# Widening the 16- and 40-row matmul operands of the attention and delta-rule heads to 72 rows, with the padding that this needs

A Trainium2 kernel in raw Bass, reviewed for correctness before it was run.

## The reference

~~~python
import math
import jax
import jax.numpy as jnp
from jax import lax
import numpy as np
D_MODEL = 2048
BATCH = 1
SEQ = 256
DEPTH = 2
N_META = 16
CHUNK = 64
Q_BLOCK = 128
NORM_EPS = 1e-6
A_HEADS = 8
A_HEAD_DIM = 128
A_Q_RANK = 512
A_KV_RANK = 256
IDX_HEADS = 16
IDX_DIM = 64
TOPK_MAX = 256
TOPK_FRAC = 4
B_HEADS = 8
B_HEAD_DIM = 128
CONV_K = 4
C_HEADS = 8
C_QK_DIM = 256
C_V_DIM = 512
ROT_BASE = 10000.0
D_FF = -(-8 * D_MODEL // (3 * 256)) * 256
A_WIDTH = A_HEADS * A_HEAD_DIM
B_WIDTH = B_HEADS * B_HEAD_DIM
HY_IN_SIZES = (A_Q_RANK, A_KV_RANK, IDX_DIM, IDX_HEADS, 3 * B_WIDTH, B_WIDTH, B_HEADS, B_HEADS)
HY_IN_COLS = sum(HY_IN_SIZES)
C_QK_WIDTH = C_HEADS * C_QK_DIM
C_V_WIDTH = C_HEADS * C_V_DIM
RET_IN_SIZES = (C_QK_WIDTH, C_QK_WIDTH, C_V_WIDTH, C_V_WIDTH)
RET_IN_COLS = sum(RET_IN_SIZES)
N_EVEN = (DEPTH + 1) // 2
N_ODD = DEPTH // 2
kernel_name = 'hybrid_dsa_gdn_retention_trunk'
def _split(x, sizes):
    out, start = [], 0
    for s in sizes:
        out.append(x[..., start:start + s])
        start += s
    return out
def _rms(x):
    xf = x.astype(jnp.float32)
    return xf * lax.rsqrt(jnp.mean(xf * xf, axis=-1, keepdims=True) + NORM_EPS)
def rmsnorm(x, gain):
    return (_rms(x) * gain.astype(jnp.float32)).astype(x.dtype)
def l2norm(x):
    xf = x.astype(jnp.float32)
    return (xf * lax.rsqrt(jnp.sum(xf * xf, axis=-1, keepdims=True) + NORM_EPS)).astype(x.dtype)
def _to_chunks(a):
    front = (-N_META) % CHUNK
    a = jnp.pad(a, [(0, 0), (front, 0)] + [(0, 0)] * (a.ndim - 2))
    b, tp = a.shape[:2]
    a = a.reshape((b, tp // CHUNK, CHUNK) + a.shape[2:])
    return jnp.moveaxis(a, 3, 1)
def _from_chunks(a, t):
    b, h, n, c, d = a.shape
    a = a.reshape(b, h, n * c, d)[:, :, n * c - t:]
    return jnp.moveaxis(a, 1, 2)
def _causal_conv(x, w):
    c = x.shape[-1]
    return lax.conv_general_dilated(
        x, w.reshape(CONV_K, 1, c).astype(x.dtype), window_strides=(1,),
        padding=[(CONV_K - 1, 0)], dimension_numbers=('NWC', 'WIO', 'NWC'),
        feature_group_count=c)
def _rotate_pairs(x, pos):
    d = x.shape[-1]
    inv = 1.0 / (ROT_BASE ** jnp.linspace(0.0, 1.0, d // 2, dtype=jnp.float32))
    ang = pos.astype(jnp.float32)[:, None] * inv[None, :]
    cos, sin = jnp.cos(ang)[:, None, :], jnp.sin(ang)[:, None, :]
    x1 = x[..., 0::2].astype(jnp.float32)
    x2 = x[..., 1::2].astype(jnp.float32)
    y = jnp.stack([x1 * cos - x2 * sin, x1 * sin + x2 * cos], axis=-1)
    return y.reshape(x.shape).astype(x.dtype)
def dsa_attention(c_q, c_kv, k_idx_raw, w_idx_raw, q_norm, w_uq, w_qidx, kv_norm, w_ukv,
                  kidx_norm, n_ctx):
    b, t, _ = c_q.shape
    cq = rmsnorm(c_q, q_norm)
    q = (cq @ w_uq).reshape(b, t, A_HEADS, A_HEAD_DIM)
    q_idx = (cq @ w_qidx).reshape(b, t, IDX_HEADS, IDX_DIM)
    kv = (rmsnorm(c_kv, kv_norm) @ w_ukv).reshape(b, t, A_HEADS, 2 * A_HEAD_DIM)
    k, v = kv[..., :A_HEAD_DIM], kv[..., A_HEAD_DIM:]
    k_idx = rmsnorm(k_idx_raw, kidx_norm).astype(jnp.float32)
    w_idx = w_idx_raw.astype(jnp.float32) * (IDX_HEADS * IDX_DIM) ** -0.5
    top_k = min(TOPK_MAX, n_ctx // TOPK_FRAC)
    scale = A_HEAD_DIM ** -0.5
    n_blk = -(-t // Q_BLOCK)
    pad = n_blk * Q_BLOCK - t
    key_pos = jnp.arange(t)
    def blocks(a):
        a = jnp.pad(a, [(0, 0), (0, pad)] + [(0, 0)] * (a.ndim - 2))
        return jnp.moveaxis(a.reshape((b, n_blk, Q_BLOCK) + a.shape[2:]), 1, 0)
    def one_block(args):
        blk, q_b, qi_b, wi_b = args
        q_pos = blk * Q_BLOCK + jnp.arange(Q_BLOCK)
        causal = key_pos[None, :] <= q_pos[:, None]
        dots = jax.nn.relu(jnp.einsum('bqhd,bsd->bqhs', qi_b.astype(jnp.float32), k_idx))
        score = jnp.einsum('bqh,bqhs->bqs', wi_b, dots)
        score = jnp.where(causal[None], score, -jnp.inf)
        _, sel = lax.top_k(score, top_k)
        valid = sel <= q_pos[None, :, None]
        k_sel = jax.vmap(lambda kk, ii: kk[ii])(k, sel)
        v_sel = jax.vmap(lambda vv, ii: vv[ii])(v, sel)
        logits = jnp.einsum('bqhd,bqkhd->bqhk', q_b, k_sel).astype(jnp.float32) * scale
        logits = jnp.where(valid[:, :, None, :], logits, -jnp.inf)
        p = jax.nn.softmax(logits, axis=-1).astype(v.dtype)
        return jnp.einsum('bqhk,bqkhd->bqhd', p, v_sel)
    out = lax.map(one_block, (jnp.arange(n_blk), blocks(q), blocks(q_idx), blocks(w_idx)))
    out = jnp.moveaxis(out, 0, 1).reshape(b, n_blk * Q_BLOCK, A_WIDTH)
    return out[:, :t]
def _chunk_gated_delta(q, k, v, beta, g):
    f32 = jnp.float32
    t = q.shape[1]
    qc, kc, vc = (_to_chunks(a.astype(f32)) for a in (q, k, v))
    bc = _to_chunks(beta[..., None])[..., 0]
    gcum = jnp.cumsum(_to_chunks(g[..., None])[..., 0], axis=-1)
    lower = jnp.tril(jnp.ones((CHUNK, CHUNK), bool))
    strict = jnp.tril(jnp.ones((CHUNK, CHUNK), bool), -1)
    decay = jnp.exp(jnp.where(lower, gcum[..., :, None] - gcum[..., None, :], -jnp.inf))
    kb = kc * bc[..., None]
    a_mat = jnp.where(strict, jnp.einsum('bhnid,bhnjd->bhnij', kb, kc) * decay, 0.0)
    eye = jnp.eye(CHUNK, dtype=f32)
    t_mat = lax.linalg.triangular_solve(eye + a_mat, jnp.broadcast_to(eye, a_mat.shape),
                                        left_side=True, lower=True, unit_diagonal=True)
    u = t_mat @ (vc * bc[..., None])
    w = t_mat @ (kb * jnp.exp(gcum)[..., None])
    qk = jnp.einsum('bhnid,bhnjd->bhnij', qc, kc) * decay
    qg = qc * jnp.exp(gcum)[..., None]
    kd = kc * jnp.exp(gcum[..., -1:] - gcum)[..., None]
    g_last = jnp.exp(gcum[..., -1])
    def step(state, xs):
        u_i, w_i, qg_i, qk_i, kd_i, gl_i = xs
        v_new = u_i - w_i @ state
        o_i = qg_i @ state + qk_i @ v_new
        state = state * gl_i[..., None, None] + jnp.swapaxes(kd_i, -1, -2) @ v_new
        return state, o_i
    b, h = qc.shape[:2]
    state0 = jnp.zeros((b, h, B_HEAD_DIM, B_HEAD_DIM), f32)
    xs = tuple(jnp.moveaxis(a, 2, 0) for a in (u, w, qg, qk, kd, g_last))
    _, o = lax.scan(step, state0, xs)
    return _from_chunks(jnp.moveaxis(o, 0, 2), t)
def gated_deltanet(qkv, z, beta_raw, a_raw, conv_w, a_log, dt_bias, o_norm):
    b, t, _ = qkv.shape
    f32 = jnp.float32
    qkv = jax.nn.silu(_causal_conv(qkv, conv_w))
    q, k, v = _split(qkv, (B_WIDTH, B_WIDTH, B_WIDTH))
    shp = (b, t, B_HEADS, B_HEAD_DIM)
    q = l2norm(q.reshape(shp)) * B_HEAD_DIM ** -0.5
    k = l2norm(k.reshape(shp))
    v = v.reshape(shp)
    beta = jax.nn.sigmoid(beta_raw.astype(f32))
    g = -jnp.exp(a_log.astype(f32)) * jax.nn.softplus(a_raw.astype(f32) + dt_bias.astype(f32))
    o = _chunk_gated_delta(q, k, v, beta, g)
    o = rmsnorm(o, o_norm) * jax.nn.silu(z.reshape(shp).astype(f32))
    return o.reshape(b, t, B_WIDTH).astype(qkv.dtype)
def _chunk_retention(q, k, v):
    f32 = jnp.float32
    t = q.shape[1]
    qc, kc, vc = (_to_chunks(a.astype(f32)) for a in (q, k, v))
    log_gamma = jnp.log(1.0 - 2.0 ** (-5.0 - jnp.arange(C_HEADS, dtype=f32)))
    pos = jnp.arange(CHUNK, dtype=f32)
    rel = pos[:, None] - pos[None, :]
    dmask = jnp.where(rel >= 0, jnp.exp(jnp.maximum(rel, 0.0)[None] * log_gamma[:, None, None]), 0.0)
    scores = jnp.einsum('bhnid,bhnjd->bhnij', qc, kc) * dmask[None, :, None]
    o_intra = scores @ vc
    q_decay = jnp.exp((pos + 1.0)[None, :] * log_gamma[:, None])
    k_decay = jnp.exp((CHUNK - 1.0 - pos)[None, :] * log_gamma[:, None])
    chunk_decay = jnp.exp(CHUNK * log_gamma)
    qd = qc * q_decay[None, :, None, :, None]
    kd = kc * k_decay[None, :, None, :, None]
    def step(r, xs):
        qd_i, kd_i, v_i = xs
        o_i = qd_i @ r
        r = r * chunk_decay[None, :, None, None] + jnp.swapaxes(kd_i, -1, -2) @ v_i
        return r, o_i
    b, h = qc.shape[:2]
    r0 = jnp.zeros((b, h, C_QK_DIM, C_V_DIM), f32)
    _, o_inter = lax.scan(step, r0, tuple(jnp.moveaxis(a, 2, 0) for a in (qd, kd, vc)))
    return _from_chunks(o_intra + jnp.moveaxis(o_inter, 0, 2), t)
def hybrid_mixer(h, w_in, q_norm, w_uq, w_qidx, kv_norm, w_ukv, kidx_norm,
                 conv_w, a_log, dt_bias, o_norm, w_out, n_ctx):
    c_q, c_kv, k_idx, w_idx, qkv, z, beta_raw, a_raw = _split(h @ w_in, HY_IN_SIZES)
    o_a = dsa_attention(c_q, c_kv, k_idx, w_idx, q_norm, w_uq, w_qidx, kv_norm, w_ukv,
                        kidx_norm, n_ctx)
    o_b = gated_deltanet(qkv, z, beta_raw, a_raw, conv_w, a_log, dt_bias, o_norm)
    return jnp.concatenate([o_a, o_b], axis=-1) @ w_out
def retention_mixer(h, w_in, w_out):
    b, t, _ = h.shape
    q, k, v, gate = _split(h @ w_in, RET_IN_SIZES)
    pos = jnp.arange(t)
    q = _rotate_pairs(q.reshape(b, t, C_HEADS, C_QK_DIM), pos)
    k = _rotate_pairs(k.reshape(b, t, C_HEADS, C_QK_DIM), pos) * C_QK_DIM ** -0.5
    o = _chunk_retention(q, k, v.reshape(b, t, C_HEADS, C_V_DIM))
    o = _rms(o).astype(h.dtype).reshape(b, t, C_V_WIDTH)
    return (jax.nn.silu(gate) * o) @ w_out
def swiglu(h, w_gate, w_up, w_down):
    return (jax.nn.silu(h @ w_gate) * (h @ w_up)) @ w_down
def setup_inputs(seed: int = 0) -> dict:
    key = jax.random.key(seed)
    keys = iter(jax.random.split(key, 32))
    f32 = jnp.float32
    def normal(shape, scale):
        return jax.random.normal(next(keys), shape, f32) * scale
    def gain(shape):
        return 1.0 + normal(shape, 0.02)
    ne, no = N_EVEN, N_ODD
    a_log = jnp.log(jax.random.uniform(next(keys), (ne, B_HEADS), f32, 1.0, 16.0))
    dt = jnp.exp(jax.random.uniform(next(keys), (ne, B_HEADS), f32,
                                    math.log(1e-3), math.log(1e-1)))
    return {
        'x': normal((BATCH, SEQ, D_MODEL), 1.0),
        'meta_tokens': normal((N_META, D_MODEL), 1.0),
        'mix_norm_pre': gain((DEPTH, D_MODEL)),
        'mix_norm_post': gain((DEPTH, D_MODEL)),
        'ffn_norm_pre': gain((DEPTH, D_MODEL)),
        'ffn_norm_post': gain((DEPTH, D_MODEL)),
        'hy_w_in': normal((ne, D_MODEL, HY_IN_COLS), D_MODEL ** -0.5),
        'dsa_q_norm': gain((ne, A_Q_RANK)),
        'dsa_w_uq': normal((ne, A_Q_RANK, A_WIDTH), A_Q_RANK ** -0.5),
        'dsa_w_qidx': normal((ne, A_Q_RANK, IDX_HEADS * IDX_DIM), A_Q_RANK ** -0.5),
        'dsa_kv_norm': gain((ne, A_KV_RANK)),
        'dsa_w_ukv': normal((ne, A_KV_RANK, 2 * A_WIDTH), A_KV_RANK ** -0.5),
        'dsa_kidx_norm': gain((ne, IDX_DIM)),
        'gdn_conv_w': normal((ne, CONV_K, 3 * B_WIDTH), CONV_K ** -0.5),
        'gdn_a_log': a_log,
        'gdn_dt_bias': dt + jnp.log(-jnp.expm1(-dt)),
        'gdn_o_norm': gain((ne, B_HEAD_DIM)),
        'hy_w_out': normal((ne, A_WIDTH + B_WIDTH, D_MODEL), (A_WIDTH + B_WIDTH) ** -0.5),
        'ret_w_in': normal((no, D_MODEL, RET_IN_COLS), D_MODEL ** -0.5),
        'ret_w_out': normal((no, C_V_WIDTH, D_MODEL), C_V_WIDTH ** -0.5),
        'ffn_w_gate': normal((DEPTH, D_MODEL, D_FF), D_MODEL ** -0.5),
        'ffn_w_up': normal((DEPTH, D_MODEL, D_FF), D_MODEL ** -0.5),
        'ffn_w_down': normal((DEPTH, D_FF, D_MODEL), D_FF ** -0.5),
    }
def reference(x, meta_tokens, mix_norm_pre, mix_norm_post, ffn_norm_pre, ffn_norm_post,
              hy_w_in, dsa_q_norm, dsa_w_uq, dsa_w_qidx, dsa_kv_norm, dsa_w_ukv, dsa_kidx_norm,
              gdn_conv_w, gdn_a_log, gdn_dt_bias, gdn_o_norm, hy_w_out,
              ret_w_in, ret_w_out, ffn_w_gate, ffn_w_up, ffn_w_down):
    b, seq, _ = x.shape
    meta = jnp.broadcast_to(meta_tokens[None].astype(x.dtype), (b, N_META, D_MODEL))
    h = jnp.concatenate([meta, x], axis=1)
    for layer in range(DEPTH):
        i = layer // 2
        u = rmsnorm(h, mix_norm_pre[layer])
        if layer % 2 == 0:
            u = hybrid_mixer(u, hy_w_in[i], dsa_q_norm[i], dsa_w_uq[i], dsa_w_qidx[i],
                             dsa_kv_norm[i], dsa_w_ukv[i], dsa_kidx_norm[i], gdn_conv_w[i],
                             gdn_a_log[i], gdn_dt_bias[i], gdn_o_norm[i], hy_w_out[i], seq)
        else:
            u = retention_mixer(u, ret_w_in[i], ret_w_out[i])
        h = h + rmsnorm(u, mix_norm_post[layer])
        u = swiglu(rmsnorm(h, ffn_norm_pre[layer]), ffn_w_gate[layer], ffn_w_up[layer],
                   ffn_w_down[layer])
        h = h + rmsnorm(u, ffn_norm_post[layer])
    return h[:, N_META:]
_drawn_inputs = setup_inputs
def setup_inputs(seed=0):
    import zlib
    import numpy as np
    out = dict(_drawn_inputs(seed))
    spreads = {}
    factors = {'ffn_norm_post': 2.968, 'dsa_kv_norm': 4.69, 'gdn_o_norm': 8.0}
    for name, (base, spread) in spreads.items():
        noise = np.random.default_rng([zlib.crc32(name.encode()), seed]).standard_normal(out[name].shape)
        drawn = base * np.exp(spread * noise) if base else spread * noise
        out[name] = jnp.asarray(drawn.astype(out[name].dtype))
    for name, factor in factors.items():
        out[name] = (out[name] * factor).astype(out[name].dtype)
    return out
~~~

## The kernel before

This version passed the check below.

Parts that the change does not touch are left out, as marked.

~~~python
from contextlib import ExitStack
import numpy as np
import concourse.bass as bass
from concourse import mybir
F32 = mybir.dt.float32
F32R = mybir.dt.float32r
ACT = mybir.ActivationFunctionType
ALU = mybir.AluOpType
AX = mybir.AxisListType
P = 128
D = 2048
META = 16
SEQ = 256
T = META + SEQ
KC = D // P
DFF = 5632
HEADS = 8
EPS = 1e-6
BLK = [(0, 128), (128, 128), (256, 16)]
ROW = [(0, 128), (128, 256), (384, 272)]
ROWS_W = 656
TOPK = 64
IDX_HEADS = 16
IDX_DIM = 64
CH = 91
NCH = 3
LP = CH * NCH
LEVELS = 7
WHOLE = 5
HALF = DFF // P // 2
SUB = HALF // 2
TROW = [(0, 0, 272), (272, 128, 144), (416, 256, 16)]
RROW = [(0, 0, 256), (256, 112, 144), (400, 240, 16)]
MASKED = -1.0e30
NONCAUSAL = -3.0e38
TAKEN = -3.4e38
TAKEN_EDGE = -3.3e38
def stage_table():
    table, at = {}, [0, 0, 0]
# ... lines 40 to 50 left out
LAG = 3
INDEX_Q = (12, 24, 12)
# ... lines 53 to 57 left out
N_DOTS = FULL1 + IDX_HEADS
INDEX_AT = {(1, 0): (0, 1)}
# ... lines 60 to 63 left out
TOP_AT = {(1, 9 + m): (0, m) for m in range(TOPK // 8 - 1)}
# ... lines 65 to 72 left out
EARLY_K = [0, 1, 2, 3, 4, 8, 9, 10, 11, 12, 13, 14]
LATE_K = [5, 6, 7, 15]
EARLY_W = len(EARLY_K) * P
# ... lines 76 to 92 left out
LAST_AT, SLOT_FREE = last_table()
# ... lines 94 to 98 left out
def trunk(nc, a, out):
    ctx = ExitStack()
    st = stage_table()
    with ctx:
        def sb(name, shape, dt=F32, c=ctx):
            return c.enter_context(nc.sbuf_tensor(name, shape, dt))
        def sem(name):
            return ctx.enter_context(nc.semaphore(name))
# ... lines 107 to 115 left out
        gains = sb("gains", [P, 8, KC])
        ones = sb("ones", [P, P])
        ident = sb("ident", [P, P])
        sq = sb("sq", [P, 2, T])
        r_pre = sb("r_pre", [P, T])
        r_post = sb("r_post", [P, T])
        r_col = sb("r_col", [P, 3])
        sq_sum = sb("sq_sum", [P, T])
        eps_col = sb("eps_col", [P, 2])
        scratch = sb("scratch", [P, 2])
        flat = u[:, :, :].rearrange("p c t -> p (c t)")
        with ExitStack() as early:
            q_index = sb("q_index", [P, 8, T], F32, early)
        with ExitStack() as first:
            y_hi = sb("y_hi", [P, KC, T], F32R, first)
            y_lo = sb("y_lo", [P, KC, T], F32R, first)
            cq_hi = sb("cq_hi", [P, 4, T], F32R, first)
            cq_lo = sb("cq_lo", [P, 4, T], F32R, first)
            ckv_hi = sb("ckv_hi", [P, 2, T], F32R, first)
            ckv_lo = sb("ckv_lo", [P, 2, T], F32R, first)
            kidx = sb("kidx", [P, T], F32, first)
            bias = sb("bias", [P, ROWS_W], F32, first)
            lat_gain = sb("lat_gain", [P, 8], F32, first)
            widx = sb("widx", [P, IDX_HEADS], F32, first)
            widx0 = sb("widx0", [P, IDX_HEADS // 2], F32, first)
            fold = sb("fold", [P, 90], F32, first)
            fold_w = sb("fold_w", [P, 2, 16], F32, first)
            levels = sb("levels", [CH, LEVELS, CH], F32, first)
            upto = sb("upto", [CH, CH], F32, first)
            conv_w = sb("conv_w", [P, HEADS, 3, 4], F32, first)
            decay8 = sb("decay8", [HEADS, 4], F32, first)
            gb_two = sb("gb_two", [32 + HEADS, 2, LP + 1], F32R, first)
            gsel_two = sb("gsel_two", [32 + HEADS, 2, LP + 1], F32R, first)
            ones_two = sb("ones_two", [32 + HEADS, P], F32R, first)
            pick = sb("pick", [32 + HEADS, HEADS], F32, first)
            cols = sb("cols", [CH, 4, NCH, HEADS], F32, first)
            conv_in = sb("conv_in", [P, 3, 3 + T], F32, first)
            conv_acc = sb("conv_acc", [P, 3, T], F32, first)
            qkv = sb("qkv", [P, 3, LP], F32, first)
            gate = sb("gate", [P, T], F32, first)
            kq = sb("kq", [P, 4, LP], F32, first)
            dec = sb("dec", [P, LP], F32, first)
            state = sb("state", [P, P], F32, first)
            v_new = sb("v_new", [CH, NCH, P], F32, first)
            kd_last = sb("kd_last", [CH, NCH], F32, first)
            top8 = sb("top8", [P, 8], F32, first)
            mx = sb("mx", [P, 3], F32, first)
            rs = sb("rs", [P, 3], F32, first)
            rinv = sb("rinv", [P, 3], F32, first)
            v_h = sb("v_h", [P, 3, P], F32, first)
            dsa_s = sb("dsa_s", [P, ROWS_W], F32, first)
            p_t = sb("p_t", [P, 432], F32, first)
            gsel = dsa_s[0:HEADS, 0:2 * LP].rearrange("p (w t) -> p w t", w=2)
        with ExitStack() as second:
            mid_hi = sb("mid_hi", [P, 32 * SEQ], F32R, second)
            mid_lo = sb("mid_lo", [P, 32 * SEQ], F32R, second)
            ffn_g = sb("ffn_g", [P, 2, T], F32, second)
            ffn_m = sb("ffn_m", [P, 2, T], F32, second)
            rope = sb("rope", [P, 2, T], F32, second)
# ... lines 175 to 179 left out
            ret_r = sb("ret_r", [P, SEQ], F32, second)
        def carve(cursor, shape):
            n = int(np.prod(shape[1:]))
            part = flat[0:shape[0], cursor[0]:cursor[0] + n]
            cursor[0] += n
            assert cursor[0] <= KC * T
            return part if len(shape) == 2 else part.rearrange("p (x y) -> p x y", x=shape[1])
        q_some = [gate[:, 0:2 * P], v_h[:, 1:3, :].rearrange("p c t -> p (c t)")]
        q_last = state[:, :]
        c1 = [0]
        lat = carve(c1, [P, 8, T])
        c2 = [0]
        at = carve(c2, [CH, NCH, CH])
        at_l = carve(c2, [CH, NCH, CH])
        qk = carve(c2, [CH, NCH, CH])
        tm = carve(c2, [CH, NCH, CH])
        tt = carve(c2, [CH, NCH, CH])
        ym = carve(c2, [CH, NCH, CH])
        kbg = carve(c2, [CH, NCH, P])
        kd = carve(c2, [CH, NCH, P])
        vb = carve(c2, [CH, NCH, P])
        wneg = carve(c2, [P, LP])
        c3 = list(c2)
        gb8 = carve(list(c2), [HEADS, 2, LP])
        qk_sq = carve(list(c2), [P, 2, T])
        q_h = carve(c3, [P, T])
        k_h = carve(c3, [P, T])
        o_sq = carve(c3, [P, T])
        o_m = carve(c3, [P, T])
        c4 = [0]
        rel = carve(c4, [P, 416])
        dmask = carve(c4, [P, 416])
        ret_s = carve(c4, [P, 416])
        v_rows = carve(c4, [P, 3, 512])
        v_t = carve(c4, [P, T])
        ret_g = carve(c4, [P, 4, SEQ])
        ps = ctx.enter_context(nc.psum_tensor("ps", [P, 8, 512], F32))
        BK_SUM, BK_D0, BK_D1, BK_0, BK_1, BK_2, BK_3 = 2, 2, 3, 4, 5, 6, 7
        h_in = [sem(f"h_in{i}") for i in range(4)]
        gains_in = sem("gains_in")
        ones_in = sem("ones_in")
        const_in = sem("const_in")
        rel_in = sem("rel_in")
        const1_in = sem("const1_in")
        piece_in = [sem("piece_in0"), sem("piece_in1")]
        hi_ready = sem("hi_ready")
        lo_ready = sem("lo_ready")
        products = sem("products")
        drained = sem("drained")
        scaled = sem("scaled")
# ... lines 230 to 243 left out
        LA = Steps(sem("lat_act"), "squared rooted hi_q hi_kv beta_exp exp ln a_exp decayed")
        LP_ = Steps(sem("lat_pe"), "summed index_w columns")
        LV = Steps(sem("lat_dve"), "pairs recip norm_q norm_kv lo shifted dt max abs one packed softplus nea decay "
# ... lines 247 to 251 left out
        TV = Steps(sem("top_dve"), " ".join(f"m{i} r{i}" for i in range(TOPK // 8)) + " chosen")
        causal = sem("causal")
        bias_done = sem("bias_done")
        CV = Steps(sem("conv_dve"), "t00 t01 t02 t03 t10 t11 t12 t13 t20 t21 t22 t23")
        CA = Steps(sem("conv_act"), "silu0 silu1 silu2 gate")
        DP = Steps(sem("dsa_pe"), "logits vturned turned attended")
        DV = Steps(sem("dsa_dve"), "scored maxed recips y_lo")
        DA = Steps(sem("dsa_act"), "vt exped probs values turned y_hi")
        GP = Steps(sem("gdn_pe"), "spread scores turned tm0 "
                   + " ".join(f"y{i} z{i} zt{i}" for i in range(1, LEVELS - 1))
                   + f" y{LEVELS - 1} zt{LEVELS - 1} w v0 k0 v1 k1 v2 o2")
        GA = Steps(sem("gdn_act"), "ln rnorm decayed decmat tm0 "
                   + " ".join(f"y{i}" for i in range(1, LEVELS)) + " w vn0 vn1 vn2")
        GV = Steps(sem("gdn_dve"), "select kq kb arg masked mats at0 tt0 rows "
# ... lines 266 to 270 left out
        GG = Steps(sem("gdn_pool"), " ".join(f"lev{i}" for i in range(1, WHOLE)))
        FP = Steps(sem("gate_pe"), "osum")
        FA = Steps(sem("gate_act"), "o ln rnorm y_hi")
        FV = Steps(sem("gate_dve"), "om0 om1 y_lo")
        RP = Steps(sem("ret_pe"), "vt0 vt1 vt2 vt3 scores o osum")
        RV = Steps(sem("ret_dve"), "s s2 recip gr y y_lo")
        RA = Steps(sem("ret_act"), "dmask vr0 vr1 vr2 vr3 g0 g1 osq g2 rooted g3 y_hi")
        RG = Steps(sem("ret_pool"), "q k pair sum")
# ... lines 279 to 289 left out
        FFN_W = SUB * P
        FULL = 16 * P
        HALF_W = 8 * P
# ... lines 293 to 297 left out
        def _(sp):
            sp.dma_start(gains[:], a["gains"]).then_inc(gains_in, 16)
            sp.dma_start(raw[:, 0], a["w_latent"][0]).then_inc(piece_in[0], 16)
            for i in range(4):
                sp.dma_start(h[:, 4 * i:4 * i + 4, :], a["x_t"][:, 4 * i:4 * i + 4, :]).then_inc(h_in[i], 16)
                if i == 0:
                    sp.dma_start(ones[:], a["ones"]).then_inc(ones_in, 16)
                if i == 1:
                    sp.dma_start(raw[:, 1], a["w_latent"][1]).then_inc(piece_in[1], 16)
            sp.dma_start(ident[:], a["ident"]).then_inc(const_in, 16)
            sp.dma_start(lat_gain[:, :], a["lat_gain"]).then_inc(const_in, 16)
            sp.dma_start(levels[:], a["levels"]).then_inc(const_in, 16)
# ... lines 310 to 364 left out
            for k0, k1 in ((0, 4), (4, 8), (8, 12), (12, 14), (14, 16)):
                sp.wait_ge(h_ready, 3 * KC + k1)
                sp.dma_start(out[:, k0:k1, :], h[:, k0:k1, META:T]).then_inc(out_done, 16)
            sp.wait_ge(out_done, 5 * 16)
        CONSTS0 = 7 * 16
        CONSTS1 = 2 * 16
        FROM = [0, 0, 0, 0, 0, META, META, META]
# ... lines 372 to 377 left out
        def _(pe):
# ... lines 379 to 522 left out
            pe.wait_ge(cleared, 1)
            def part(i, s, k0, k1, ahead=None, quarter=None):
                piece, _, tile, _ = head_at(i)
                if quarter is not None:
                    pe.wait_ge(quarter_lo, quarter + 1)
                    pe.wait_ge(drained, tile + s - 1)
                elif k0 == 0:
                    open_tile(piece + s, tile + s)
                last = multiply(ps[:, s % 2, 0:T], s % 2, k0, k1 - k0, lambda k: x_hi[:, k0 + k],
                                lambda k: x_lo[:, k0 + k], k0 == 0, k1 == KC, piece=piece + s, ahead=ahead)
                if k1 == KC:
                    last.then_inc(products, 1)
            def index_pair(i, slot):
                for c in INDEX_AT.get((i, slot), ()) if isinstance(i, int) else ():
                    if c >= 2:
                        pe.wait_ge(relued, c - 1)
                    if i == 2:
                        pe.wait_ge(GA.sem, GA.after("ln", 1))
                    bank = BK_D0 + c % 2
                    if c < FOLD0:
                        half = slice(IDX_DIM * (c % 2), IDX_DIM * (c % 2) + IDX_DIM)
                        if c < LAST2:
                            o, q, keys = ps[:, bank, 0:P], q_some[c // 4][half, c // 2 % 2 * P:c // 2 % 2 * P + P], P
                            pe.wait_ge(packed, 4 * (c // 2) + 4)
                        else:
                            o, q, keys = ps[:, bank, 0:T], q_last[half, :], T
                            pe.wait_ge(packed, 16)
                        mm(o, q, kidx[half, 0:keys], True, True).then_inc(dots, 1)
                    elif c == FOLD0:
                        pe.wait_ge(scored, scored_after(LAST2 - 1))
                        last = mm(ps[0:64, bank, 0:P], fold[:, 26:90], v_h[:, 0, :], True, True)
                        last.then_inc(dots, 1)
                    elif c == FOLD2:
                        pe.wait_ge(LV.sem, LV.after("widx"))
                        pe.wait_ge(relued, FOLD0)
                        for q in range(2):
                            last = mm(ps[0:16, bank, 0:T], fold_w[:, q, :], dsa_s[:, q * T:(q + 1) * T], q == 0, q == 1)
                        last.then_inc(dots, 1)
                    else:
# ... lines 562 to 564 left out
                           ).then_inc(dots, 1)
            def dsa_q(i):
                piece, _, tile, _ = dsa_at(i)
                open_tile(piece, tile)
                multiply(ps[:, 0, 0:T], 0, 0, 4, lambda k: cq_hi[:, k], lambda k: cq_lo[:, k]).then_inc(products, 1)
            def dsa_kv(i, bank=BK_D0):
                piece, _, tile, _ = dsa_at(i)
                open_tile(piece + 1, tile + 1)
                multiply(ps[:, 1, 0:T], 1, 0, 2, lambda k: ckv_hi[:, k, 0:T], lambda k: ckv_lo[:, k, 0:T]
                         ).then_inc(products, 1)
                multiply(ps[:, bank, 0:T], 1, 2, 2, lambda k: ckv_hi[:, k, 0:T], lambda k: ckv_lo[:, k, 0:T]
                         ).then_inc(products, 1)
            def dsa_vturn(i):
                pe.wait_ge(DA.sem, DA.after("probs", i))
                for b, (q0, n) in enumerate(BLK):
                    last = nc.tensor.transpose(ps[0:n, BK_D1, b * P:(b + 1) * P], p_t[:, q0:q0 + n], ident[:])
                last.then_inc(DP.sem, 1)
            def dsa_logits(i, g=None):
                if g is not None:
                    pe.wait_ge(GA.sem, GA.after("ln", g))
                pe.wait_ge(drained, dsa_at(i)[2] + 2)
                pe.wait_ge(DA.sem, DA.after("vt", i))
                for b, (q0, n) in enumerate(BLK):
                    keys = ROW[b][1]
                    o = ps[0:n, BK_D0, 128 * b:128 * b + keys] if b < 2 else ps[0:n, BK_D1, 0:keys]
                    last = mm(o, q_h[:, q0:q0 + n], k_h[:, 0:keys], True, True)
                last.then_inc(DP.sem, 1)
            def dsa_turn(i):
                dsa_vturn(i)
                for kb, (c0, qf, nq) in enumerate(TROW):
                    k0, nk = BLK[kb]
                    for b, (q0, n) in enumerate(BLK):
                        if b >= kb:
                            c = c0 + q0 - qf
                            last = nc.tensor.transpose(ps[0:nk, BK_D0, c:c + n],
                                                       dsa_s[0:n, ROW[b][0] + k0:ROW[b][0] + k0 + nk],
                                                       ident[0:n, 0:n])
                last.then_inc(DP.sem, 1)
            def dsa_attend(i):
                pe.wait_ge(DA.sem, DA.after("turned", i))
                for kb, (c0, qf, nq) in enumerate(TROW):
                    nk = BLK[kb][1]
                    last = mm(ps[:, BK_D1, qf:qf + nq], v_h[0:nk, kb, :], p_t[0:nk, c0:c0 + nq], kb == 0, kb == 2)
                last.then_inc(DP.sem, 1)
            def dsa_end(i):
                pe.wait_ge(DV.sem, DV.after("y_lo", i))
            def c(n):
                return slice(n * CH, (n + 1) * CH)
            def out_sum(i):
                pe.wait_ge(FA.sem, FA.after("o", i))
                mm(ps[:, BK_1, 0:T], ones[:], o_sq, True, True).then_inc(FP.sem, 1)
            def gdn_sums(i):
                pe.wait_ge(gdn_squared, i + 1)
                for w in range(2):
                    if isinstance(i, int) and i == 0:
                        last = mm(ps[:, BK_0 + w, 0:T], ones[:], kq[:, 2 + w, 0:T], True, True)
                    else:
                        last = mm(ps[:, BK_D0 + w, 0:T], ones[:], qk_sq[:, w], True, True)
                last.then_inc(gdn_summed, 1)
            def gdn_spread(i, f):
                pe.wait_ge(GV.sem, GV.after("select", i))
                mm(ps[:, BK_2, 0:LP + 1], ones_two[:], gsel_two[:, 0, :], True, True)
                mm(ps[:, BK_3, 0:LP + 1], ones_two[:], gsel_two[:, 1, :], True, True).then_inc(GP.sem, 1)
            def gdn_scores(i):
                pe.wait_ge(GV.sem, GV.after("kb", i))
                for n in range(NCH):
                    mm(ps[0:CH, BK_0, c(n)], kq[:, 0, c(n)], kq[:, 2, c(n)], True, True)
# ... lines 632 to 634 left out
            def gdn_turn(i):
# ... lines 636 to 638 left out
                for n in range(NCH):
                    nc.tensor.transpose(ps[0:CH, BK_2, n * P:(n + 1) * P], kq[:, 0, c(n)], ident[:])
                for n in range(NCH):
                    last = nc.tensor.transpose(ps[0:CH, BK_3, n * P:(n + 1) * P], qkv[:, 2, c(n)], ident[:])
                last.then_inc(GP.sem, 1)
            def gdn_tm0(i):
                pe.wait_ge(GV.sem, GV.after("tt0", i))
                for n in range(NCH):
                    last = nc.tensor.transpose(ps[0:CH, BK_0, c(n)], tt[:, n], ident[0:CH, 0:CH])
                last.then_inc(GP.sem, 1)
            def gdn_y_ready(i, l):
# ... lines 650 to 655 left out
            def gdn_z_ready(i, l):
                pe.wait_ge(GA.sem, GA.after(f"y{l}", i))
                pe.wait_ge(GV.sem, GV.after(f"tt{l - 1}" if l > 1 else "rows", i))
            def gdn_y(i, l, ready=True):
                if ready:
# ... lines 661 to 815 left out
            for k in range(2):
                mm(ps[:, BK_0, 0:T], ones[:], q_index[:, 4 + k], k == 0, k == 1)
            mm(ps[:, BK_1, 0:T], ones[:], q_index[:, 6], True, True).then_inc(LP_.sem, 1)
            part(0, 0, 8, 16)
            for b in range(2):
# ... lines 821 to 844 left out
            with pe.Fori(0, HEADS - LAG) as i:
                mixer_body(i + 3, i + 2, i + 1, i)
            def mix(n, k0, k1):
                piece, _, tile, _ = LAST_AT[f"mix{n}"]
                if k0 == 0:
# ... lines 850 to 967 left out
            def ret_round(i, norm=None):
# ... lines 969 to 999 left out
                pe.wait_ge(RG.sem, RG.after("sum", i))
                mm(ps[:, BK_2, 0:SEQ], ones[:], ret_sq[:, 0], True, True).then_inc(RP.sem, 1)
                ret_tile(i, 11, META)
            ret_round(0, 4)
# ... lines 1004 to 1012 left out
        def _(act):
# ... lines 1014 to 1185 left out
            def index_pair(i, slot):
                for c in INDEX_AT.get((i, slot), ()) if isinstance(i, int) else ():
                    bank, at0 = BK_D0 + c % 2, T * (c % 2)
                    act.wait_ge(dots, c + 1)
                    if c == FOLD0:
                        nc.scalar.activation(p_t[0:64, 0:P], ps[0:64, bank, 0:P], ACT.Copy).then_inc(relued, 1)
                    elif c == FOLD2:
                        nc.scalar.activation(p_t[64:80, 0:T], ps[0:16, bank, 0:T], ACT.Copy).then_inc(relued, 1)
                    else:
                        keys = P if c < LAST2 else T if c < FOLD0 else 2 * P
# ... lines 1196 to 1207 left out
            def gate_of(i, f):
# ... lines 1209 to 1211 left out
                nc.scalar.activation(gate[:], r_post[:], ACT.Silu).then_inc(CA.sem, 1)
            def dsa_vt(i, bank=BK_D0):
                act.wait_ge(products, dsa_at(i)[1] + 3)
                nc.scalar.activation(p_t[:, 0:T], ps[:, bank, 0:T], ACT.Copy).then_inc(DA.sem, 1)
            def dsa_values(i):
                act.wait_ge(DP.sem, DP.after("vturned", i))
# ... lines 1218 to 1233 left out
            def dsa_turned(i):
                act.wait_ge(DP.sem, DP.after("turned", i))
                nc.scalar.activation(p_t[:, 0:416], ps[:, BK_D0, 0:416], ACT.Copy)
                nc.scalar.activation(p_t[0:16, 416:432], ps[0:16, BK_D0, 416:432], ACT.Copy).then_inc(DA.sem, 1)
            def dsa_y(i):
                act.wait_ge(DP.sem, DP.after("attended", i))
# ... lines 1240 to 1253 left out
            def gdn_decayed(i):
                act.wait_ge(GP.sem, GP.after("spread", i))
                nc.scalar.activation(dec[:], ps[:, BK_2, 0:LP], ACT.Exp).then_inc(GA.sem, 1)
            def gdn_decmat(i):
                act.wait_ge(GV.sem, GV.after("arg", i))
# ... lines 1259 to 1274 left out
            def gdn_w(i):
                act.wait_ge(GP.sem, GP.after("w", i))
                nc.scalar.activation(wneg, ps[:, BK_1, 0:LP], ACT.Copy, scale=-1.0).then_inc(GA.sem, 1)
            def gdn_v(i, n):
                act.wait_ge(GP.sem, GP.after(f"v{n}", i))
# ... lines 1280 to 1566 left out
        def _(dve):
            V = nc.vector
# ... lines 1569 to 1619 left out
            def x_low(norm, k):
                t0 = FROM[norm]
                dve.wait_ge(x_hi_ready, KC * (norm // 2) + k + 1)
                V.scalar_tensor_tensor(x_lo[:, ds1(k), t0:T], h[:, ds1(k), t0:T], gains[:, norm, ds1(k)],
                                       x_hi[:, ds1(k), t0:T], ALU.mult, ALU.subtract).then_inc(x_lo_ready, 1)
            def scale(norm, k0, k1):
                t0 = FROM[norm]
                r = ps[:, BK_3, t0:T].unsqueeze(1).to_broadcast([P, k1 - k0, T - t0])
                V.tensor_tensor(u[:, k0:k1, t0:T], u[:, k0:k1, t0:T], r, ALU.mult).then_inc(scaled, k1 - k0)
            def residual(norm, k0, k1):
                t0 = FROM[norm]
                dve.wait_ge(scaled, KC * (norm // 2) + k1)
                V.tensor_tensor(h[:, k0:k1, t0:T], h[:, k0:k1, t0:T], u[:, k0:k1, t0:T], ALU.add
                                ).then_inc(h_ready, k1 - k0)
            def out_proj(stage, n_sub, width, next_width, t0, add, norm, begun=False):
                _, sig, _ = st[stage]
# ... lines 1636 to 1677 left out
                dve.wait_ge(products, sig + 2 * s + 2)
                if s < 3:
                    V.tensor_tensor(conv_in[:, s, 3:3 + T], ps[:, s % 2, 0:T], r_pre[:], ALU.mult
                                    ).then_inc(drained, 1)
                else:
                    if not first:
                        dve.wait_ge(CA.sem, CA.after("gate", i - 1))
                    V.tensor_tensor(r_post[:], ps[:, s % 2, 0:T], r_pre[:], ALU.mult).then_inc(drained, 1)
            def conv(i, s, taps):
                for k in taps:
                    if k == 0:
                        dve.wait_ge(drained, head_at(i)[2] + s + 1)
                        if not (isinstance(i, int) and i == 0):
                            dve.wait_ge(CA.sem, CA.after(f"silu{s}", i - 1))
                        V.tensor_scalar(conv_acc[:, s], conv_in[:, s, 0:T], conv_w[:, ds1(i), s, 0:1], None,
                                        ALU.mult).then_inc(CV.sem, 1)
                    else:
                        dve.wait_ge(CV.sem, CV.after(f"t{s}{k - 1}", i))
                        V.scalar_tensor_tensor(conv_acc[:, s], conv_in[:, s, k:k + T], conv_w[:, ds1(i), s, k:k + 1],
                                               conv_acc[:, s], ALU.mult, ALU.add).then_inc(CV.sem, 1)
            split_lo_part(0, 1, range(4))
            dve.wait_ge(const_in, CONSTS0)
            for r in (0, 32):
                V.tensor_copy(pick[r:r + HEADS, :], ident[r:r + HEADS, r:r + HEADS])
            V.tensor_copy(ones_two[:], ones[0:32 + HEADS, :])
            dve.wait_ge(drained, 8)
            V.tensor_tensor(v_h[0:16, 1, :].rearrange("p (m q) -> p m q", m=8),
                            lat[0:16, 7, 2 * P:T].unsqueeze(1).to_broadcast([16, 8, 16]),
                            fold[0:16, 16:24].unsqueeze(2).to_broadcast([16, 8, 16]), ALU.mult).then_inc(LV.sem, 1)
            dve.wait_ge(LA.sem, LA.after("rooted"))
            V.reciprocal(kq[:, 1:4, 0:T], kq[:, 1:4, 0:T]).then_inc(LV.sem, 1)
            take_tile(0, 0)
            split_lo_part(0, 2, range(4))
            dve.wait_ge(LV.sem, LV.after("recip"))
            for k in range(4):
                last = V.scalar_tensor_tensor(lat[:, k], lat[:, k], lat_gain[:, k:k + 1], kq[:, 1, 0:T],
                                              ALU.mult, ALU.mult)
            last.then_inc(LV.sem, 1)
            V.scalar_tensor_tensor(kidx[:], lat[:, 6], lat_gain[:, 6:7], kq[:, 3, 0:T], ALU.mult, ALU.mult)
            for k in range(4, 6):
                last = V.scalar_tensor_tensor(lat[:, k], lat[:, k], lat_gain[:, k:k + 1], kq[:, 2, 0:T],
                                              ALU.mult, ALU.mult)
            last.then_inc(LV.sem, 1)
            dve.wait_ge(LA.sem, LA.after("hi_kv"))
            V.tensor_tensor(cq_lo[:], lat[:, 0:4], cq_hi[:], ALU.subtract)
            V.tensor_tensor(ckv_lo[:, :, 0:T], lat[:, 4:6], ckv_hi[:, :, 0:T], ALU.subtract).then_inc(LV.sem, 1)
            take_tile(0, 1)
            split_lo_part(0, 3, range(4))
            take_tile(0, 2)
# ... lines 1727 to 1732 left out
            dve.wait_ge(LV.sem, LV.after("dt"))
            V.tensor_scalar(gb8[:, 0, 0:T], gsel[:, 0, 0:T], 0.0, None, ALU.max).then_inc(LV.sem, 1)
            V.scalar_tensor_tensor(gsel[:, 1, 0:T], gsel[:, 0, 0:T], -1.0, gsel[:, 0, 0:T], ALU.mult, ALU.min
                                   ).then_inc(LV.sem, 1)
# ... lines 1737 to 1751 left out
            for n in range(NCH):
                c = slice(n * CH, (n + 1) * CH)
                V.tensor_tensor_scan(gb8[:, 0, c], ones[0:HEADS, 0:CH], gsel[:, 0, c], 0.0, ALU.mult, ALU.add
                                     ).then_inc(LV.sem, 1)
            dve.wait_ge(LV.sem, LV.after("scan2"))
            V.tensor_copy(gb_two[0:HEADS, :, 0:LP], gb8[:]).then_inc(LV.sem, 1)
            dve.wait_ge(LV.sem, LV.after("two_hi"))
            V.tensor_tensor(gb_two[32:32 + HEADS, :, 0:LP], gb8[:], gb_two[0:HEADS, :, 0:LP], ALU.subtract
                            ).then_inc(LV.sem, 1)
            dve.wait_ge(LP_.sem, LP_.after("index_w"))
# ... lines 1762 to 1771 left out
            def index_pair(i, slot):
                if not isinstance(i, int):
                    return
                for c in INDEX_AT.get((i, slot), ()):
                    if LAST2 <= c < FULL1:
                        continue
                    dve.wait_ge(relued, c + 1)
                    keys = P if c < LAST2 else 2 * P
                    one = dsa_s[:, T * (c % 2):T * (c % 2) + keys]
                    acc, w = (v_h[:, 0, :], widx0[:, c:c + 1]) if c < LAST2 else (
                        bias[:, P:3 * P], widx[:, c - FULL1:c - FULL1 + 1])
# ... lines 1783 to 1789 left out
                rnd, m = TOP_AT[i, slot]
                n, acc = [(80, p_t[0:80, 0:T]), (P, bias[:, P:3 * P])][rnd]
                if m == 0:
                    dve.wait_ge(causal, 2 + rnd)
                else:
                    dve.wait_ge(TV.sem, TV.after(f"r{m - 1}", rnd))
                V.max(top8[0:n, :], acc).then_inc(TV.sem, 1)
                dve.wait_ge(TV.sem, TV.after(f"m{m}", rnd))
                V.match_replace(acc, top8[0:n, :], acc, TAKEN).then_inc(TV.sem, 1)
                if m == TOPK // 8 - 1:
                    dve.wait_ge(TV.sem, TV.after(f"r{m}", rnd))
                    if rnd == 0:
                        V.tensor_scalar(bias[64:P, 0:P], p_t[0:64, 0:P], TAKEN_EDGE, MASKED, ALU.is_gt, ALU.mult)
                        V.tensor_scalar(bias[0:16, 3 * P:ROWS_W], p_t[64:80, 0:T], TAKEN_EDGE, MASKED, ALU.is_gt,
                                        ALU.mult).then_inc(TV.sem, 1)
# ... lines 1805 to 1808 left out
            def dsa_take_q(i):
                dve.wait_ge(products, dsa_at(i)[1] + 1)
                V.tensor_copy(q_h, ps[:, 0, 0:T]).then_inc(drained, 1)
            def dsa_take_k(i):
                dve.wait_ge(products, dsa_at(i)[1] + 2)
                V.tensor_copy(k_h, ps[:, 1, 0:T]).then_inc(drained, 1)
            def dsa_score(i):
                dve.wait_ge(DP.sem, DP.after("logits", i))
# ... lines 1817 to 1839 left out
            def bank(b):
                return ps[0:CH, b, 0:LP].rearrange("p (n t) -> p n t", n=NCH)
            def rows(b):
                return ps[0:CH, b, 0:NCH * P].rearrange("p (n t) -> p n t", n=NCH)
            def gdn_select(i):
                V.tensor_scalar(gsel_two[:], gb_two[:], pick[:, ds1(i)], None, ALU.mult).then_inc(GV.sem, 1)
            def gdn_kq(i):
                dve.wait_ge(GA.sem, GA.after("rnorm", i))
# ... lines 1848 to 1869 left out
            def gdn_rows(i):
                dve.wait_ge(GP.sem, GP.after("turned", i))
                V.tensor_tensor(kbg, rows(BK_2), over(cols[:, 3, :, ds1(i)], P), ALU.mult)
                V.tensor_tensor(kd, rows(BK_2), over(kd_last[:].unsqueeze(2), P), ALU.mult)
                V.tensor_tensor(vb, rows(BK_3), over(cols[:, 1, :, ds1(i)], P), ALU.mult).then_inc(GV.sem, 1)
            def gdn_tt0(i):
                dve.wait_ge(GV.sem, GV.after("mats", i))
                V.tensor_tensor(at_l, at, each(levels[:, 0]), ALU.mult).then_inc(GV.sem, 1)
                dve.wait_ge(GV.sem, GV.after("at0", i))
                V.tensor_tensor(tt, each(ident[0:CH, 0:CH]), at_l, ALU.subtract).then_inc(GV.sem, 1)
            def gdn_level(i, l):
                if l >= WHOLE:
# ... lines 1882 to 2147 left out
            def ret_round(i):
                first = isinstance(i, int) and i == 0
                for s in range(12):
# ... lines 2151 to 2178 left out
                    if s == 8:
                        dve.wait_ge(RP.sem, RP.after("scores", i))
                        dve.wait_ge(RA.sem, RA.after("dmask", i))
                        V.scalar_tensor_tensor(ret_s[:, 0:400], ps[:, BK_D0, 0:400], (2 * P) ** -0.5, dmask[:, 0:400],
                                               ALU.mult, ALU.mult).then_inc(RV.sem, 1)
                        V.scalar_tensor_tensor(ret_s[0:16, 400:416], ps[0:16, BK_D0, 400:416], (2 * P) ** -0.5,
                                               dmask[0:16, 400:416], ALU.mult, ALU.mult).then_inc(RV.sem, 1)
            ret_round(0)
# ... lines 2187 to 2189 left out
            out_proj("ret_out", 2, FULL, FULL, META, False, 5, begun=True)
            ffn(1, 6)
            take_r(7, r_col)
            scale(7, 0, 4)
            for k0, k1, k2 in ((0, 4, 8), (4, 8, 12), (8, 12, 14), (12, 14, 16)):
                if k1 == 12:
                    dve.wait_ge(weighed, 4)
                scale(7, k1, k2)
                residual(7, k0, k1)
            residual(7, 14, KC)
        @block.gpsimd
        def _(pool):
            G = nc.gpsimd
            G.memset(eps_col[:, 0:1], EPS)
            G.memset(eps_col[:, 1:2], 1.0)
            G.memset(scratch[:], 1.0)
            G.memset(conv_in[:, :, 0:3], 0.0)
            G.memset(qkv[:, :, T:LP], 0.0)
            G.memset(kq[:, 0:2, T:LP], 0.0)
            G.memset(gb8[:, :, T:LP], 0.0)
            G.memset(conv_acc[:, 2, 0:P], 0.0)
            G.memset(gb_two[:].bitcast(F32), 0.0)
            G.memset(pick[:], 0.0)
            G.memset(p_t[0:64, P:T], NONCAUSAL)
            G.memset(bias[0:64, 0:P], 0.0)
            G.memset(gsel[:, :, T:LP], 0.0).then_inc(cleared, 1)
            for t in range(8):
                pool.wait_ge(drained, INDEX_Q[2] + t + 1)
                G.tensor_copy(q_some[t // 4][:, 64 * (t % 4):64 * (t % 4) + 64], q_index[:, t, 64:P]).then_inc(packed, 1)
                G.tensor_copy(q_last[:, 16 * t:16 * t + 16], q_index[:, t, 2 * P:T]).then_inc(packed, 1)
            def hide_folded():
                pool.wait_ge(relued, FOLD2 + 1)
                G.affine_select(out=p_t[0:64, 0:P], in_=p_t[0:64, 0:P], pattern=[[-1, P]], compare_op=ALU.is_ge,
                                fill=NONCAUSAL, base=64, channel_multiplier=1).then_inc(causal, 1)
                pool.wait_ge(causal, 1)
                G.affine_select(out=p_t[0:80, 0:T], in_=p_t[0:80, 0:T], pattern=[[-1, T]], compare_op=ALU.is_ge,
                                fill=NONCAUSAL, base=2 * P - 64, channel_multiplier=1).then_inc(causal, 1)
            def hide_later(b):
                q0, n = BLK[b]
                acc = bias[0:n, ROW[b][0]:ROW[b][0] + ROW[b][1]]
                pool.wait_ge(scored, scored_after(N_DOTS - 1))
                G.affine_select(out=acc, in_=acc, pattern=[[-1, ROW[b][1]]], compare_op=ALU.is_ge, fill=NONCAUSAL,
                                base=q0, channel_multiplier=1).then_inc(causal, 1)
            def finish_bias(b):
                q0, n = BLK[b]
                acc = bias[0:n, ROW[b][0]:ROW[b][0] + ROW[b][1]]
                pool.wait_ge(TV.sem, TV.after("chosen", b % 2))
                G.affine_select(out=acc, in_=acc, pattern=[[-1, ROW[b][1]]], compare_op=ALU.is_ge, fill=MASKED,
                                base=q0, channel_multiplier=1).then_inc(bias_done, 1)
            def level(i, l):
                if l == 1:
# ... lines 2241 to 2295 left out
def kernel(**inputs):
# ... lines 2297 to 2351 left out
    arrays["log_gamma"] = np.tile(log_gamma.astype(np.float32), (P, 1))
# ... lines 2353 to 2359 left out
    aps = {k: nc.dram_tensor(f"in_{k}", v.shape, mybir.dt.from_np(v.dtype), kind="ExternalInput").ap()
           for k, v in arrays.items()}
    out = nc.dram_tensor("out_t", (P, KC, SEQ), F32, kind="ExternalOutput").ap()
# ... lines 2363 to 2367 left out
~~~

## The change

Several matmuls in the head loop use few rows or columns of the PE array: the 16-token tail block of the sparse attention, and the 40-row spread of the gate sums. The change gives each of them at least `FULL_ROWS = 72` rows or columns, so that they take the same full-array shape as their neighbours. The extra operand rows are made harmless by zero weights: zero rows in `gb_two` and `pick`, zeroed tails of `p_t` and `dsa_s`, and zero entries of the identity. The extra logits rows are computed and never read.

~~~diff
--- before.py
+++ after.py
@@ -11,8 +11,9 @@
 D = 2048
 META = 16
 SEQ = 256
 T = META + SEQ
+FULL_ROWS = 72
 KC = D // P
 DFF = 5632
 HEADS = 8
 EPS = 1e-6
@@ -143,12 +144,12 @@
             levels = sb("levels", [CH, LEVELS, CH], F32, first)
             upto = sb("upto", [CH, CH], F32, first)
             conv_w = sb("conv_w", [P, HEADS, 3, 4], F32, first)
             decay8 = sb("decay8", [HEADS, 4], F32, first)
-            gb_two = sb("gb_two", [32 + HEADS, 2, LP + 1], F32R, first)
-            gsel_two = sb("gsel_two", [32 + HEADS, 2, LP + 1], F32R, first)
-            ones_two = sb("ones_two", [32 + HEADS, P], F32R, first)
-            pick = sb("pick", [32 + HEADS, HEADS], F32, first)
+            gb_two = sb("gb_two", [FULL_ROWS, 2, LP + 1], F32R, first)
+            gsel_two = sb("gsel_two", [FULL_ROWS, 2, LP + 1], F32R, first)
+            ones_two = sb("ones_two", [FULL_ROWS, P], F32R, first)
+            pick = sb("pick", [FULL_ROWS, HEADS], F32, first)
             cols = sb("cols", [CH, 4, NCH, HEADS], F32, first)
             conv_in = sb("conv_in", [P, 3, 3 + T], F32, first)
             conv_acc = sb("conv_acc", [P, 3, T], F32, first)
             qkv = sb("qkv", [P, 3, LP], F32, first)
@@ -201,8 +202,9 @@
         wneg = carve(c2, [P, LP])
         c3 = list(c2)
         gb8 = carve(list(c2), [HEADS, 2, LP])
         qk_sq = carve(list(c2), [P, 2, T])
+        q_and_k = carve(list(c3), [P, 2 * T])
         q_h = carve(c3, [P, T])
         k_h = carve(c3, [P, T])
         o_sq = carve(c3, [P, T])
         o_m = carve(c3, [P, T])
@@ -585,26 +587,28 @@
                 pe.wait_ge(drained, dsa_at(i)[2] + 2)
                 pe.wait_ge(DA.sem, DA.after("vt", i))
                 for b, (q0, n) in enumerate(BLK):
                     keys = ROW[b][1]
+                    n = max(n, FULL_ROWS)
                     o = ps[0:n, BK_D0, 128 * b:128 * b + keys] if b < 2 else ps[0:n, BK_D1, 0:keys]
-                    last = mm(o, q_h[:, q0:q0 + n], k_h[:, 0:keys], True, True)
+                    last = mm(o, q_and_k[:, q0:q0 + n], k_h[:, 0:keys], True, True)
                 last.then_inc(DP.sem, 1)
             def dsa_turn(i):
                 dsa_vturn(i)
                 for kb, (c0, qf, nq) in enumerate(TROW):
                     k0, nk = BLK[kb]
                     for b, (q0, n) in enumerate(BLK):
                         if b >= kb:
                             c = c0 + q0 - qf
-                            last = nc.tensor.transpose(ps[0:nk, BK_D0, c:c + n],
-                                                       dsa_s[0:n, ROW[b][0] + k0:ROW[b][0] + k0 + nk],
-                                                       ident[0:n, 0:n])
+                            rows = max(n, FULL_ROWS)
+                            last = nc.tensor.matmul(ps[0:nk, BK_D0, c:c + n],
+                                                    dsa_s[0:rows, ROW[b][0] + k0:ROW[b][0] + k0 + nk],
+                                                    ident[0:rows, 0:n], is_transpose=True)
                 last.then_inc(DP.sem, 1)
             def dsa_attend(i):
                 pe.wait_ge(DA.sem, DA.after("turned", i))
                 for kb, (c0, qf, nq) in enumerate(TROW):
-                    nk = BLK[kb][1]
+                    nk = max(BLK[kb][1], FULL_ROWS)
                     last = mm(ps[:, BK_D1, qf:qf + nq], v_h[0:nk, kb, :], p_t[0:nk, c0:c0 + nq], kb == 0, kb == 2)
                 last.then_inc(DP.sem, 1)
             def dsa_end(i):
                 pe.wait_ge(DV.sem, DV.after("y_lo", i))
@@ -1698,9 +1702,9 @@
             split_lo_part(0, 1, range(4))
             dve.wait_ge(const_in, CONSTS0)
             for r in (0, 32):
                 V.tensor_copy(pick[r:r + HEADS, :], ident[r:r + HEADS, r:r + HEADS])
-            V.tensor_copy(ones_two[:], ones[0:32 + HEADS, :])
+            V.tensor_copy(ones_two[:], ones[0:FULL_ROWS, :])
             dve.wait_ge(drained, 8)
             V.tensor_tensor(v_h[0:16, 1, :].rearrange("p (m q) -> p m q", m=8),
                             lat[0:16, 7, 2 * P:T].unsqueeze(1).to_broadcast([16, 8, 16]),
                             fold[0:16, 16:24].unsqueeze(2).to_broadcast([16, 8, 16]), ALU.mult).then_inc(LV.sem, 1)
@@ -2210,8 +2214,10 @@
             G.memset(conv_acc[:, 2, 0:P], 0.0)
             G.memset(gb_two[:].bitcast(F32), 0.0)
             G.memset(pick[:], 0.0)
             G.memset(p_t[0:64, P:T], NONCAUSAL)
+            G.memset(p_t[:, 416:432], 0.0)
+            G.memset(dsa_s[:, 2 * T:ROWS_W], 0.0)
             G.memset(bias[0:64, 0:P], 0.0)
             G.memset(gsel[:, :, T:LP], 0.0).then_inc(cleared, 1)
             for t in range(8):
                 pool.wait_ge(drained, INDEX_Q[2] + t + 1)
~~~

## The check

The check is the build for the chip, then a run in the instruction-level simulator with its race detector on. The run must end, and the outputs must be finite and agree with the reference within bounds. The ways it can end:

A. it passes
B. a data race: two accesses to the same memory (SBUF, PSUM or DRAM) that nothing orders, a PSUM bank conflict among them
C. a semaphore race: a wait that different increments can meet, or an increment or clear that is not ordered with a wait and can change what the wait sees
D. deadlock or hang: instructions wait on each other for ever, whether the build finds the cycle, the simulator stops, or the run times out
E. NaN or inf turns up in an output or on the way
F. wrong values: finite, but they differ from the reference by more than the check allows
G. a read of memory that was never written or still holds another tile's data, or an access out of bounds
H. the build refuses the kernel: no space, an operand or instruction that the hardware rules do not allow, or a check of the builder such as low-precision accumulation
I. the chip stops the program with an error

## The review, before the run

**Gate spread.** `gb_two`, `gsel_two`, `ones_two` and `pick` grow in partitions only, so the bytes per partition are unchanged. `G.memset(gb_two[:]...)` and `G.memset(pick[:], 0.0)` cover all 72 rows. DVE then fills rows 0:8 and 32:40, so rows 40:72 of `gsel_two` are 0 and the sum is unchanged. `ones[0:FULL_ROWS, :]` lies inside `ones`. Safe.

**Logits.** For b=2, `q_and_k[:, 256:328]` is 16 columns of q plus `k_h[:, 0:56]`. `q_and_k` is carved from a copy of `c3`, so it starts at `q_h`, and `k_h` follows directly. The offset is 3063 and the end is 3607, under 4352. The existing wait `drained, dsa_at(i)[2] + 2` covers both halves.

The output grows to `ps[0:72, BK_D1, 0:272]`. By the Trainium skill's PSUM page, the start flag now clears written-bits in three quadrants of the bank instead of one. The visible users of that bank finish their accumulation groups within one function, so no open group loses its bits. The visible full-height readers of the bank also touch partitions 0:16, so they were already ordered.

**Turn.** For b=2 the PE now reads `dsa_s[0:72, 384:656]`, so rows 16:72 are read too.
- Columns 384:544 were filled by the index stage. The FOLD2 matmul reads `dsa_s[:, q * T:(q + 1) * T]` for q=0,1 over all partitions, so they are written.
- Columns 544:656 come from the new memset.
- Ordering: PE waits `cleared`, and `DA.after("probs", i)` follows the ACT index writes.

The identity slice `[0:72, 0:16]` is zero below row 16, so stale finite rows add nothing. The output `[nk, 16]` fits its columns. The call uses `matmul(..., is_transpose=True)` with a non-square identity. A builder check for a square one would refuse it, and no shown line settles this.

**Attend.** `p_t[16:72, 416:432]` is zeroed. The visible writers later touch only columns 0:416 and `p_t[0:16, 416:432]`, so the zeros survive every head. `v_h[16:72, 2, :]` holds packed index queries: `q_some[1]` is `v_h[:, 1:3, :]`, and t=4..7 fill all 256 columns on all partitions. PE has waited for `packed` 16. Zero times finite is zero.

**Semaphores.** `cleared` still gets one increment, on the last memset. No counts change, and the new memsets precede it in Pool order.

**Least trusted place.** `gsel` is `dsa_s[0:8, 0:546]`, so the new `G.memset(dsa_s[:, 2 * T:ROWS_W], 0.0)` overlaps it in columns 544 and 545.
- Column 544 is `gsel[:, 1, 271]`, written later by DVE. DVE already had to be ordered after the `pick` memset before it copied into `pick`. In the Pool code shown, the only increment that can give that order is `cleared`, which follows the new memset too.
- Column 545 is written again by `G.memset(gsel[:, :, T:LP], 0.0)` on the same engine, with no semaphore between. The value is 0 either way. By the skill's GPSIMD page, each core works through its own partitions, so the same core writes these bytes twice in order. A detector that demands a wait for any same-engine overlap would report it. The code does wait on its own semaphores for same-engine read-after-write, but no shown line settles write-after-write.

**Numerics.** The useful sums gain only zero terms.

Chances: A 54%, B 25%, C 1%, D 2%, E 3%, F 3%, G 3%, H 8%, I 1%.

Forecast: A

## The result

The version failed with a data race.

~~~text
RaceCondition: Single-core race (core 0)
WRITE(dsa_s) without proper synchronization with prior op WRITE(dsa_s) which is Pool instruction #17, but this WRITE is only synchronized with Pool instructions through #4.
Prior Instruction I-14262 :  PL Memset out=[dt.float32@dsa_s_set+544:[[656, 128], [1, 112]]] mode=Const constant=0 
Current Instruction I-14264 :  PL Memset out=[dt.float32@dsa_s_set+272:[[656, 8], [273, 2]]] mode=Const constant=0  update:S[cleared]++1
~~~

## The repair

A later version passed the same check. Against the failing version:

~~~diff
--- before.py
+++ after.py
@@ -594,21 +594,21 @@
                 last.then_inc(DP.sem, 1)
             def dsa_turn(i):
                 dsa_vturn(i)
                 for kb, (c0, qf, nq) in enumerate(TROW):
                     k0, nk = BLK[kb]
                     for b, (q0, n) in enumerate(BLK):
                         if b >= kb:
                             c = c0 + q0 - qf
                             rows = max(n, FULL_ROWS)
-                            last = nc.tensor.matmul(ps[0:nk, BK_D0, c:c + n],
-                                                    dsa_s[0:rows, ROW[b][0] + k0:ROW[b][0] + k0 + nk],
-                                                    ident[0:rows, 0:n], is_transpose=True)
+                            last = nc.tensor.transpose(ps[0:nk, BK_D0, c:c + rows],
+                                                       dsa_s[0:rows, ROW[b][0] + k0:ROW[b][0] + k0 + nk],
+                                                       ident[0:rows, 0:rows])
                 last.then_inc(DP.sem, 1)
             def dsa_attend(i):
                 pe.wait_ge(DA.sem, DA.after("turned", i))
                 for kb, (c0, qf, nq) in enumerate(TROW):
                     nk = max(BLK[kb][1], FULL_ROWS)
                     last = mm(ps[:, BK_D1, qf:qf + nq], v_h[0:nk, kb, :], p_t[0:nk, c0:c0 + nq], kb == 0, kb == 2)
                 last.then_inc(DP.sem, 1)
             def dsa_end(i):
                 pe.wait_ge(DV.sem, DV.after("y_lo", i))
@@ -2212,19 +2212,19 @@
             G.memset(kq[:, 0:2, T:LP], 0.0)
             G.memset(gb8[:, :, T:LP], 0.0)
             G.memset(conv_acc[:, 2, 0:P], 0.0)
             G.memset(gb_two[:].bitcast(F32), 0.0)
             G.memset(pick[:], 0.0)
             G.memset(p_t[0:64, P:T], NONCAUSAL)
             G.memset(p_t[:, 416:432], 0.0)
             G.memset(dsa_s[:, 2 * T:ROWS_W], 0.0)
             G.memset(bias[0:64, 0:P], 0.0)
-            G.memset(gsel[:, :, T:LP], 0.0).then_inc(cleared, 1)
+            G.memset(gsel[:, 0, T:LP], 0.0).then_inc(cleared, 1)
             for t in range(8):
                 pool.wait_ge(drained, INDEX_Q[2] + t + 1)
                 G.tensor_copy(q_some[t // 4][:, 64 * (t % 4):64 * (t % 4) + 64], q_index[:, t, 64:P]).then_inc(packed, 1)
                 G.tensor_copy(q_last[:, 16 * t:16 * t + 16], q_index[:, t, 2 * P:T]).then_inc(packed, 1)
             def hide_folded():
                 pool.wait_ge(relued, FOLD2 + 1)
                 G.affine_select(out=p_t[0:64, 0:P], in_=p_t[0:64, 0:P], pattern=[[-1, P]], compare_op=ALU.is_ge,
                                 fill=NONCAUSAL, base=64, channel_multiplier=1).then_inc(causal, 1)
                 pool.wait_ge(causal, 1)
~~~

## Which parts matter

Each of these was run through the same check:

- only the part of the repair at lines 603 to 605 (from `last = nc.tensor.matmul(ps[0:nk, BK_D0, c:c + n],`) of the failing version: failed with a data race, as before

## Why

**The fault.** The change adds two Pool memsets, and the output of the second overlaps a memset that was already there:

`G.memset(dsa_s[:, 2 * T:ROWS_W], 0.0)`
`G.memset(bias[0:64, 0:P], 0.0)`
`G.memset(gsel[:, :, T:LP], 0.0).then_inc(cleared, 1)`

`gsel` has no memory of its own. It is `dsa_s[0:HEADS, 0:2 * LP].rearrange("p (w t) -> p w t", w=2)`, that is, columns 0 to 545 of partitions 0 to 7 of `dsa_s`.

With T = 272 and LP = 91 * 3 = 273, `gsel[:, :, T:LP]` is the element t = 272 of each of the two planes. These are columns 272 and 273 + 272 = 545. The new memset covers columns 544 to 655 on all 128 partitions. Both write column 545 on partitions 0 to 7.

The message shows the same two patterns. The prior write is `dsa_s_set+544:[[656, 128], [1, 112]]`: start 544, 112 columns. The current write is `dsa_s_set+272:[[656, 8], [273, 2]]`: columns 272 and 545 on eight partitions. The two numbers between which they lie, I-14262 and I-14264, leave room for exactly the `bias` memset.

Nothing orders the two writes in the detector's sense. No `pool.wait_ge` stands among the opening memsets, and the only increment is on the last of them. The dsa_s memset is the thirteenth memset in the Pool block. It is reported as `Pool instruction #17`, while the later write is synchronised only `through #4`. Counted from one, that puts #4 just before the first memset, so no memset of the block is known to be complete. Program order on Pool did not count for the detector here.

In the version before, the opening memsets shown wrote disjoint bytes. The missing waits therefore did no harm until the new line came.

**The repair.** The line that removes the fault is

`G.memset(gsel[:, 0, T:LP], 0.0).then_inc(cleared, 1)`

It now writes column 272 only, which lies below 544. Column 545 is still zeroed, by the dsa_s memset, so `gsel[:, 1, T:LP]` loses nothing. This is a cure, because the double write is gone. No wait is added and no count changes; `cleared` still gets its one increment from the last memset.

The other hunk swaps `nc.tensor.matmul(..., is_transpose=True)` with a 72-by-16 identity for `nc.tensor.transpose` with a 72-by-72 one. Run alone it failed with a data race, as before, so it does not cure this fault. It touches PE instructions only and changes neither memset. Of its wider outputs, the spill at columns 272:328 is overwritten by a later transpose of the same function. The spill at 416:472 is overwritten in partitions 0:16 only, and neither the rest of it nor the spill at 432:488 is read by `dsa_turned`.

**Not settled.** The `gsel` line alone was not run. By the message it removes the reported race. Whether the non-square transpose would then pass is open: the failing version stopped at the race first. Column 544, which is `gsel[:, 1, 271]` and is later written by DVE, is still covered by the new memset in the repaired version, and that version passed.

## On a chip

Probably no harm: both memsets write 0.0, so either order leaves column 545 at zero. By the Trainium skill's GPSIMD page each core serves its own 16 partitions, so partitions 0 to 7 belong to one core in both writes. This rests on that page and the code; no chip run is shown.

## The review in hindsight

The review found the cause and chose another letter. It named the least trusted place exactly: the new dsa_s memset overlaps `gsel`, and column 545 "is written again by `G.memset(gsel[:, :, T:LP], 0.0)` on the same engine, with no semaphore between". It even said that a detector "that demands a wait for any same-engine overlap would report it". It then gave A 54% and B 25%.

What went wrong is the weight given to "The value is 0 either way" and to the argument that one core writes the bytes twice in order. Both speak about harm on the chip. The check asks whether something orders two accesses, and equal values do not answer that.

The review also does not say whether the passing version already held such a pair. The opening Pool memsets, all printed, could have been compared. Every earlier pair is disjoint, for example `eps_col[:, 0:1]` and `eps_col[:, 1:2]`. So these memsets of the passing version gave no licence for an unsynchronised overlap on Pool.

The printed code also pointed the other way. In `hide_folded`, two overlapping `affine_select` calls on the same engine are separated by `pool.wait_ge(causal, 1)`. That pair also has a read after a write, so it is not proof, but it was reason to give B more.

Its doubt about the non-square transpose did not turn out to be the first failure.

## What to carry to other kernels

When a change adds or widens a memset, list every view that aliases the buffer and compute the columns of each one that the same engine also writes. Two Pool writes to the same SBUF bytes with no wait between them were reported as a race here, though both wrote 0.0. Make the regions disjoint, as the repair did. A passing version is evidence for an unordered pair only if it held such an overlapping pair already.
